# A change to a kernel

A Trainium2 kernel in Tile. Each change is traced through the code before it is run; then its result is given, and at the end why.

## The inputs

From the reference program:

~~~python
D_MODEL = 1024
BATCH = 1
SEQ = 512
DEPTH = 2
N_MIXERS = 2
EPS = 1e-6
ATTN_HEADS = 16
ATTN_KV_HEADS = 4
ATTN_HEAD_DIM = D_MODEL // ATTN_HEADS
ATTN_GROUP = ATTN_HEADS // ATTN_KV_HEADS
WINDOW = 128
BLOCK = 128
ROPE_THETA = 500000.0
ROPE_DIM = ATTN_HEAD_DIM // 4
Q_W = ATTN_HEADS * ATTN_HEAD_DIM
KV_W = ATTN_KV_HEADS * ATTN_HEAD_DIM
MEM_LEN = 256
MEM_HEADS = 4
MEM_HEAD_DIM = 128
MEM_W = MEM_HEADS * MEM_HEAD_DIM
LRU_WIDTH = D_MODEL
LRU_BLOCKS = 8
LRU_BLOCK_DIM = LRU_WIDTH // LRU_BLOCKS
LRU_C = 8.0
CONV_WIDTH = 4
CONV_LEFT = (CONV_WIDTH - 1) // 2
ATTN_IN_W = Q_W + 2 * KV_W + MEM_W
LRU_IN_W = 2 * LRU_WIDTH + MEM_W
MIX_OUT_W = Q_W + MEM_W
D_FF = 4 * D_MODEL
NEG = -1e30
kernel_name = "hybrid_window_gqa_rglru_memxattn_encoder"
_drawn_inputs = setup_inputs
def setup_inputs(seed: int = 0) -> dict:
    key = jax.random.key(seed)
    ks = jax.random.split(key, 24)
    n_attn = (DEPTH + N_MIXERS - 1) // N_MIXERS
    n_lru = DEPTH // N_MIXERS
    f32 = jnp.float32
    def nrm(k, shape, scale):
        return jax.random.normal(k, shape, f32) * scale
    u = jax.random.uniform(ks[20], (n_lru, 2, LRU_WIDTH), f32, minval=0.9, maxval=0.999)
    s = u ** (1.0 / LRU_C)
    lam = jnp.log(s) - jnp.log1p(-s)
    positions = (jnp.arange(SEQ, dtype=jnp.int32)[None, :]
                 + jax.random.randint(ks[21], (BATCH, 1), 0, 1024, dtype=jnp.int32))
    return {
        "x": nrm(ks[0], (BATCH, SEQ, D_MODEL), 1.0),
        "mem": nrm(ks[1], (BATCH, MEM_LEN, D_MODEL), 1.0),
        "positions": positions,
        "mix_norm": 1.0 + nrm(ks[2], (DEPTH, D_MODEL), 0.05),
        "mlp_norm": 1.0 + nrm(ks[3], (DEPTH, D_MODEL), 0.05),
        "mem_norm": 1.0 + nrm(ks[4], (D_MODEL,), 0.05),
        "final_norm": 1.0 + nrm(ks[5], (D_MODEL,), 0.05),
        "w_mem_kv": nrm(ks[6], (DEPTH, D_MODEL, 2 * MEM_W), D_MODEL ** -0.5),
        "w_out": nrm(ks[7], (DEPTH, MIX_OUT_W, D_MODEL), MIX_OUT_W ** -0.5),
        "w_up": nrm(ks[8], (DEPTH, D_MODEL, D_FF), D_MODEL ** -0.5),
        "w_down": nrm(ks[9], (DEPTH, D_FF, D_MODEL), D_FF ** -0.5),
        "attn_w_in": nrm(ks[10], (n_attn, D_MODEL, ATTN_IN_W), D_MODEL ** -0.5),
        "attn_sinks": nrm(ks[11], (n_attn, ATTN_HEADS), 0.5),
        "lru_w_in": nrm(ks[12], (n_lru, D_MODEL, LRU_IN_W), D_MODEL ** -0.5),
        "lru_conv_w": nrm(ks[13], (n_lru, CONV_WIDTH, LRU_WIDTH), CONV_WIDTH ** -0.5),
        "lru_conv_b": nrm(ks[14], (n_lru, LRU_WIDTH), 0.02),
        "lru_wa": nrm(ks[15], (n_lru, 2, LRU_BLOCKS, LRU_BLOCK_DIM, LRU_BLOCK_DIM), LRU_BLOCK_DIM ** -0.5),
        "lru_ba": nrm(ks[16], (n_lru, 2, LRU_WIDTH), 0.02),
        "lru_wx": nrm(ks[17], (n_lru, 2, LRU_BLOCKS, LRU_BLOCK_DIM, LRU_BLOCK_DIM), LRU_BLOCK_DIM ** -0.5),
        "lru_bx": nrm(ks[18], (n_lru, 2, LRU_WIDTH), 0.02),
        "lru_lambda": lam,
    }
def setup_inputs(seed=0):
    import zlib
    import numpy as np
    out = dict(_drawn_inputs(seed))
    spreads = {}
    factors = {'mem_norm': 8.0,
     'attn_sinks': 24.929,
     'lru_ba': 64.0,
     'lru_bx': 61.561,
     'lru_conv_b': 3.362}
    for name, (base, spread) in spreads.items():
        noise = np.random.default_rng([zlib.crc32(name.encode()), seed]).standard_normal(out[name].shape)
        drawn = base * np.exp(spread * noise) if base else spread * noise
        out[name] = __import__('jax').numpy.asarray(drawn.astype(out[name].dtype))
    for name, factor in factors.items():
        out[name] = (out[name] * factor).astype(out[name].dtype)
    return out
~~~

## The kernel

This version passes the check below. Parts that the changes do not touch are left out, as marked.

~~~python
from contextlib import ExitStack
import numpy as np
import concourse.bass as bass
import concourse.tile as tile
from concourse import mybir
from concourse._compat import with_exitstack
F32 = mybir.dt.float32
F32R = mybir.dt.float32r
I32 = mybir.dt.int32
AF = mybir.ActivationFunctionType
ALU = mybir.AluOpType
AX = mybir.AxisListType.X
PSUM = bass.MemoryType.PSUM
EPS = 1e-6
NEG = -1e30
S = 512
M = 256
D = 1024
KD = D // 128
NT = S // 128
MAGIC = 12582912.0
TWO_PI = 2.0 * np.pi
PI_BELOW = 3.141592
N_WTS = 208
C_MIX, C_MLP, C_MEM, C_FIN = 0, 16, 32, 40
C_CW, C_CB, C_BA, C_BX, C_LAM = 48, 80, 88, 104, 120
C_FREQ, C_SIGN, C_HPI, C_END = 136, 137, 138, 139
AHEAD_W = 250
AHEAD_E = 300
AHEAD_R = 60
AHEAD_T = 60
RAWS = 10
FIN_AT = 5
PRODUCTS = (1, 6, 7, 5, 3, 2, 4)
def two_pi_parts():
    parts, rest = [], TWO_PI
    for _ in range(3):
        e = np.floor(np.log2(rest)) - 6
        p = np.floor(rest / 2.0 ** e) * 2.0 ** e
        parts.append(float(p))
        rest -= p
    parts.append(float(np.float32(rest)))
    return parts
@with_exitstack
def trunk(ctx: ExitStack, tc, xT_d, memT_d, wts_d, cols_d, ident_d, mask_d, pos_d, sink_d, outT_d, out_d, order):
    nc = tc.nc
    V, A, T = nc.vector, nc.scalar, nc.tensor
    const = ctx.enter_context(tc.tile_pool(name="const", bufs=1))
    wp = ctx.enter_context(tc.tile_pool(name="wp", bufs=3))
    P = nc.gpsimd
    st = ctx.enter_context(tc.tile_pool(name="st", bufs=2))
    ps_m = ctx.enter_context(tc.tile_pool(name="ps_m", bufs=3, space=PSUM))
    ps_a = ctx.enter_context(tc.tile_pool(name="ps_a", bufs=2, space=PSUM))
    cols = const.tile([128, C_END], F32, name="cols")
    ident = const.tile([128, 128], F32, name="ident")
    ones = const.tile([128, 128], F32, name="ones")
    mask = const.tile([128, 384], F32, name="mask")
    sink = const.tile([128, 16], F32, name="sink")
    nsink = const.tile([128, 16], F32, name="nsink")
    m_bc = const.tile([128, M], F32, name="m_bc")
    m_col = const.tile([128, 2], F32, name="m_col")
    xall = const.tile([128, KD, S], F32, name="xT")
    xT = [xall[:, c] for c in range(KD)]
    def ahead(n):
        return tc.high_priority(offset=n)
    def col(i):
        return cols[:, i:i + 1]
    fetched = []
    def load_w(*key):
        if fetched:
            return split_w(*fetched.pop(0), key)
        return split_w(*fetch_w(), key)
    def fetch_w(pool=None):
        raw = (pool or wp).tile([128, 1024], F32, tag="raw", name="raw")
        nc.sync.dma_start(out=raw, in_=wts_d[fetch_n[0]])
        fetch_n[0] += 1
        return (raw,)
    fetch_n = [0]
    def split_w(raw, key):
        order.append(key)
        h = wp.tile([128, 1024], F32R, tag="wh", name="wh")
        l = wp.tile([128, 1024], F32R, tag="wl", name="wl")
        with ahead(AHEAD_W):
            A.copy(out=h, in_=raw)
            V.tensor_tensor(out=l, in0=raw, in1=h.bitcast(F32), op=ALU.subtract)
        return h, l
    def mm3(out, lhsT, rhs, start, stop):
        T.matmul(out, lhsT=lhsT[0], rhs=rhs[0], start=start, stop=False)
        T.matmul(out, lhsT=lhsT[0], rhs=rhs[1], start=False, stop=False)
        T.matmul(out, lhsT=lhsT[1], rhs=rhs[0], start=False, stop=stop)
    def part(pair, *idx):
        return (pair[(slice(None), 0) + idx], pair[(slice(None), 1) + idx])
    def wcol(w, i, n=128):
        return (w[0][:, i * n:(i + 1) * n], w[1][:, i * n:(i + 1) * n])
    def tok(t):
        return slice(t * 128, (t + 1) * 128)
    def mtile(n=S, name="mm"):
        return ps_m.tile([128, n], F32, tag="mm", name=name)
    def split(dst, src):
        A.copy(out=dst[0], in_=src)
        V.tensor_tensor(out=dst[1], in0=src, in1=dst[0].bitcast(F32), op=ALU.subtract)
    def split_scaled(dst, src, g):
        A.activation(out=dst[0], in_=src, func=AF.Copy, scale=g)
        V.scalar_tensor_tensor(out=dst[1], in0=src, scalar=g, in1=dst[0].bitcast(F32),
                               op0=ALU.mult, op1=ALU.subtract)
    def add_square(acc, src, first):
        if first:
            A.activation(out=acc, in_=src, func=AF.Square)
        else:
            sq = st.tile([128, S], F32, tag="sq", name="sq")[:, :src.shape[-1]]
            A.activation(out=sq, in_=src, func=AF.Square)
            V.tensor_tensor(out=acc, in0=acc, in1=sq, op=ALU.add)
    def rstd_of(acc, n, bc, pool=None):
        with ahead(AHEAD_R):
            r = rstd_cols([acc], n)
            nt = n // 128
            dg = (pool or st).tile([128, 4, 128], F32, tag="dg" if pool else "sq", name="dg")
            for t in range(nt):
                V.tensor_scalar(out=dg[:, t, :], in0=ident, scalar1=r[:, t:t + 1], scalar2=None, op0=ALU.mult)
            pb = ps_a.tile([128, S], F32, tag="pv", name="ps_bc", bufs=1)
            T.matmul(pb[:, :n], lhsT=ones, rhs=dg[:, :nt, :].rearrange("p t c -> p (t c)"), start=True, stop=True)
            A.copy(out=bc, in_=pb[:, :n])
        return r
    def rstd_cols(accs, n):
        nt = n // 128
        ps = ps_a.tile([128, S], F32, tag="pv", name="ps_ss", bufs=1)
        for t in range(nt):
            for i, acc in enumerate(accs):
                T.matmul(ps[:, t:t + 1], lhsT=acc[:, tok(t)], rhs=ones[:, 0:1], start=i == 0, stop=i == len(accs) - 1)
        v = st.tile([128, 4], F32, tag="v", name="v")[:, :nt]
        q = st.tile([128, 4], F32, tag="q", name="q")[:, :nt]
        r = st.tile([128, 4], F32, tag="r", name="r")[:, :nt]
        V.tensor_scalar(out=v, in0=ps[:, :nt], scalar1=1.0 / D, scalar2=EPS, op0=ALU.mult, op1=ALU.add)
        A.activation(out=q, in_=v, func=AF.Sqrt)
        V.reciprocal(out=r, in_=q)
        V.scalar_tensor_tensor(out=q, in0=r, scalar=-0.5, in1=r, op0=ALU.mult, op1=ALU.mult)
        V.tensor_tensor(out=q, in0=q, in1=v, op=ALU.mult)
        V.scalar_tensor_tensor(out=r, in0=q, scalar=1.5, in1=r, op0=ALU.add, op1=ALU.mult)
        return r
    def norm_in(pool, gcol):
        h = []
        acc = st.tile([128, S], F32, tag="acc", name="acc", bufs=1)
        for c in range(KD):
            t = pool.tile([128, 2, S], F32R, tag="h", name="h", bufs=KD)
            split_scaled(part(t), xT[c], col(gcol + c))
            add_square(acc, xT[c], c == 0)
            h.append(t)
        bc = st.tile([128, S], F32, tag="bc", name="bc", bufs=1)
        return h, rstd_of(acc, S, bc), bc
    def norm_full(pool, gcol):
        acc = st.tile([128, S], F32, tag="acc", name="acc", bufs=1)
        for c in range(KD):
            add_square(acc, xT[c], c == 0)
        bc = st.tile([128, S], F32, tag="bc", name="bc", bufs=1)
        rstd_of(acc, S, bc)
        h = []
        for c in range(KD):
            x = st.tile([128, S], F32, tag="sq", name="xn")
            V.scalar_tensor_tensor(out=x, in0=xT[c], scalar=col(gcol + c), in1=bc, op0=ALU.mult, op1=ALU.mult)
            t = pool.tile([128, 2, S], F32R, tag="h", name="h", bufs=KD)
            split(part(t), x)
            h.append(t)
        return h
    def proj(w, h, name):
        ps = mtile(S, name)
        for k in range(KD):
            mm3(ps, wcol(w, k), part(h[k]), k == 0, k == KD - 1)
        return ps
    def add_x(c, ps, cut=slice(0, S)):
        with ahead(AHEAD_E):
            V.tensor_tensor(out=xT[c][:, cut], in0=xT[c][:, cut], in1=ps, op=ALU.add)
    def w_out_group(l, row, o):
        for n2 in range(4):
            w = load_w("o", f"w_out{l}", row, n2 * 256)
            for n in range(2):
                ps = mtile(S, "ps_o")
                for k in range(4):
                    mm3(ps, wcol(w, n * 4 + k), part(o[k]), k == 0, k == 3)
                add_x(n2 * 2 + n, ps)
    def load_mem(pool, bufs=KD):
        raws, hs = [], []
        for c in range(KD):
            raw = pool.tile([128, M], F32, tag="mraw", name="mraw", bufs=bufs)
            nc.sync.dma_start(out=raw, in_=memT_d[c])
            raws.append(raw)
        for c in range(KD):
            t = pool.tile([128, 2, M], F32R, tag="memH", name="memH", bufs=KD)
            split_scaled(part(t), raws[c], col(C_MEM + c))
            hs.append(t)
        return raws, hs
    def mkv_tiles(pool):
        return ([pool.tile([128, 2, M], F32R, tag="mkh", name="mkh", bufs=4) for _ in range(4)],
                [pool.tile([128, 2, S], F32R, tag="mvh", name="mvh", bufs=2) for _ in range(2)])
    def mem_kv(l, pool, memH, mkh, mvh, stats=None, after_load=lambda: None):
        for i in range(4):
            w = load_w("s", f"w_mem{l}", i * 128)
            after_load()
            ps = ps_a.tile([128, M], F32, tag=("sc", "pt")[i % 2], name="ps_mk")
            for k in range(KD):
                mm3(ps, wcol(w, k), part(memH[k]), k == 0, k == KD - 1)
            if i == 0 and stats:
                stats()
            t = pool.tile([128, M], F32, tag="mkf", name="mkf", bufs=2)
            with ahead(AHEAD_E):
                V.tensor_tensor(out=t, in0=ps, in1=m_bc, op=ALU.mult)
            split(part(mkh[i]), t)
        for i in range(2):
            ps = [mtile(256, "ps_mv") for _ in range(2)]
            for half in range(2):
                w = load_w("m", f"w_mem{l}", half * 512, 512 + i * 256)
                after_load()
                for t in range(2):
                    for k in range(4):
                        mm3(ps[t], part(memH[half * 4 + k], tok(t)), wcol(w, k, 256), half == 0 and k == 0,
                            half == 1 and k == 3)
            for t in range(2):
                with ahead(AHEAD_E):
                    split_scaled(part(mvh[t], slice(i * 256, (i + 1) * 256)), ps[t], m_col[:, t:t + 1])
    def mem_attn(pool, w_in, col0, mkh, mvh, h, bc, o, bufs=2):
        for hd in range(4):
            ps = proj(load_w("s", w_in, col0 + hd * 128), h, "ps_mq")
            q = pool.tile([128, 2, S], F32R, tag="mq", name="mq", bufs=2)
            if bc is None:
                split_scaled(part(q), ps, 128.0 ** -0.5)
            else:
                qf = pool.tile([128, S], F32, tag="mqf", name="mqf", bufs=2)
                V.scalar_tensor_tensor(out=qf, in0=ps, scalar=128.0 ** -0.5, in1=bc, op0=ALU.mult, op1=ALU.mult)
                split(part(q), qf)
            p = pool.tile([128, NT, M], F32, tag="mp", name="mp", bufs=2)
            nm = pool.tile([128, NT], F32, tag="mnm", name="mnm", bufs=2)
            sm = pool.tile([128, NT], F32, tag="msm", name="msm", bufs=2)
            for g in range(2):
                sc = ps_a.tile([128, 2, M], F32, tag="sc", name="sc")
                for t2 in range(2):
                    mm3(sc[:, t2, :], part(q, tok(g * 2 + t2)), part(mkh[hd]), True, True)
                V.tensor_reduce(out=nm[:, g * 2:g * 2 + 2], in_=sc, axis=AX, op=ALU.max, negate=True)
                for t2 in range(2):
                    t = g * 2 + t2
                    A.activation(out=p[:, t, :], in_=sc[:, t2, :], func=AF.Exp, bias=nm[:, t:t + 1], scale=1.0,
                                 accum_out=sm[:, t:t + 1])
            V.reciprocal(out=sm, in_=sm)
            for t in range(NT):
                A.activation(out=p[:, t, :], in_=p[:, t, :], func=AF.Copy, scale=sm[:, t:t + 1])
            op = ps_a.tile([128, S], F32, tag="pv", name="pv", bufs=1)
            for m in range(2):
                pt = ps_a.tile([128, S], F32, tag="pt", name="pt")
                for t in range(NT):
                    T.transpose(pt[:, tok(t)], p[:, t, tok(m)], ident)
                ptr = pool.tile([128, 2, S], F32R, tag="mpt", name="mpt", bufs=2)
                split(part(ptr), pt)
                mm3(op, part(mvh[m], tok(hd)), part(ptr), m == 0, m == 1)
            split(part(o[hd]), op)
    class Quad:
        def __init__(self, pool, mat, k0, n0, first=False):
            self.a, self.pool, self.first = {}, pool, first
            self.key = ("q", mat, k0, n0)
        def raw(self, i, j):
            if (i, j) not in self.a:
                t = fetch_w(None if self.first or (i, j) == (0, 1) else self.pool)[0]
                order.append(self.key + (i, j))
                self.a[i, j] = t
            return self.a[i, j]
        def operand(self, i):
            a = self.raw
            if i == 1:
                a(0, 0), a(1, 0), a(1, 1)
                op = split_raw(a(0, 0))
                with ahead(AHEAD_W):
                    P.tensor_tensor(out=a(0, 0), in0=a(0, 0), in1=a(1, 0), op=ALU.add)
                    self.n = self.pool.tile([128, 1024], F32, tag="raw", name="wsum")
                    P.tensor_tensor(out=self.n, in0=a(0, 0), in1=a(1, 1), op=ALU.add)
            elif i == 6:
                op = split_raw(self.n)
                a(0, 1)
                with ahead(AHEAD_W):
                    P.tensor_tensor(out=a(1, 0), in0=a(1, 0), in1=a(1, 1), op=ALU.add)
            elif i == 7:
                op = split_raw(a(0, 0))
            elif i == 5:
                op = split_raw(a(1, 0))
                with ahead(AHEAD_W):
                    P.tensor_tensor(out=self.n, in0=self.n, in1=a(0, 1), op=ALU.add)
            else:
                op = split_raw({3: self.n, 2: a(0, 1), 4: a(1, 1)}[i])
            return op
    def split_raw(raw):
        h = wp.tile([128, 1024], F32R, tag="wh", name="wh")
        l = wp.tile([128, 1024], F32R, tag="wl", name="wl")
        with ahead(AHEAD_W):
            A.copy(out=h, in_=raw)
            V.tensor_tensor(out=l, in0=raw, in1=h.bitcast(F32), op=ALU.subtract)
        return h, l
    def blocks_of(pool):
        return {n: pool.tile([128, 4, 256], F32, tag=f"b{n}", name=f"b{n}", bufs=1) for n in (11, 12, 21, 22, 0)}
    def activations(pool, tag, b, bufs):
        def factor(i, fine=False):
            t = pool.tile([128, 2, 4, 256], F32R, tag=tag, name=tag, bufs=bufs)
            src = b[{1: 11, 6: 0, 7: 12, 5: 11, 3: 22, 2: 21, 4: 0}[i]]
            with ahead(AHEAD_T):
                if i == 4:
                    V.tensor_tensor(out=b[0], in0=b[0], in1=b[21], op=ALU.subtract)
                for k in (((0, 2), (2, 4)) if i == 1 else ((0, 4),)):
                    k = slice(*k)
                    h, l, x = t[:, 0, k], t[:, 1, k], src[:, k]
                    if i == 6:
                        A.activation(out=h, in_=x, func=AF.Copy, scale=-1.0)
                        V.scalar_tensor_tensor(out=l, in0=x, scalar=-1.0, in1=h.bitcast(F32), op0=ALU.mult,
                                               op1=ALU.subtract)
                    else:
                        split((h, l), x)
                if i == 1:
                    V.tensor_tensor(out=b[11], in0=b[11], in1=b[12], op=ALU.subtract)
                    V.tensor_tensor(out=b[0], in0=b[22], in1=b[11], op=ALU.add)
                    V.tensor_tensor(out=b[12], in0=b[22], in1=b[12], op=ALU.subtract)
            return t
        return factor
    def seven(quads, factor, taken):
        x, y, z = {}, {}, {}
        for i in PRODUCTS:
            t = factor(i)
            for q, w in enumerate(quads):
                wh, wl = w.operand(i)
                if i in (1, 2, 7):
                    {1: x, 2: y, 7: z}[i][q] = seven_bank()
                bank = (x if i in (1, 6, 5, 3) else y if i == 2 else z)[q]
                for p in range(2):
                    out = bank[:, p * 256:(p + 1) * 256]
                    for k in range(4):
                        c = slice((p * 4 + k) * 128, (p * 4 + k + 1) * 128)
                        first, last = i in (1, 2, 7) and p == 0 and k == 0, p == 1 and k == 3
                        T.matmul(out, lhsT=wh[:, c], rhs=t[:, 0, k], start=first, stop=False,
                                 skip_group_check=True)
                        T.matmul(out, lhsT=wh[:, c], rhs=t[:, 1, k], start=False, stop=False,
                                 skip_group_check=True)
                        T.matmul(out, lhsT=wl[:, c], rhs=t[:, 0, k], start=False, stop=last,
                                 skip_group_check=True)
                with ahead(AHEAD_E):
                    taken(q, i, bank.rearrange("p (a t) -> p a t", a=2))
    n_bank = [0]
    def seven_bank():
        n_bank[0] += 1
        if n_bank[0] % 5 < 3:
            return mtile(S, "ps_7")
        return ps_a.tile([128, S], F32, tag=("sc", "pt")[n_bank[0] % 2], name="ps_7")
    HALVES = (slice(0, 256), slice(256, 512))
    def mlp(l, extra=None):
        hpm = tc.tile_pool(name=f"hm{l}", bufs=7, side="right")
        hm = hpm.__enter__()
        with tc.tile_pool(name=f"raws{l}", bufs=RAWS) as rp, tc.tile_pool(name=f"mlp{l}", bufs=2) as up:
            b = blocks_of(up)
            acc = st.tile([128, S], F32, tag="acc", name="acc", bufs=1)
            for c in range(KD):
                for t in range(2):
                    A.activation(out=b[(11, 12, 21, 22)[c % 2 * 2 + t]][:, c // 2], in_=xT[c][:, HALVES[t]],
                                 func=AF.Copy, scale=col(C_MLP + 8 * l + c))
                add_square(acc, xT[c], c == 0)
            bc = st.tile([128, S], F32, tag="bc", name="bc", bufs=1)
            make = activations(hm, "h7", b, 7)
            h = {}
            def h_of(i):
                if i not in h:
                    h[i] = make(i)
                    if i == 1:
                        rstd_of(acc, S, bc)
                return h[i]
            def emit_up(g):
                if g == 0:
                    for i in PRODUCTS:
                        h_of(i)
                b.update(blocks_of(up))
                def taken(q, i, bank):
                    k = slice(q * 2, q * 2 + 2)
                    if i in (1, 6):
                        A.copy(out=b[{1: 11, 6: 21}[i]][:, k], in_=bank)
                    elif i == 5:
                        A.copy(out=b[22][:, k], in_=bank)
                        finish(22, k, zs[q], True)
                    elif i == 7:
                        zs[q] = bank
                    else:
                        finish({3: 12, 2: 11, 4: 21}[i], k, bank, i != 3)
                def finish(n, k, bank, more):
                    u = b[n][:, k]
                    if more:
                        V.tensor_tensor(out=u, in0=bank, in1=u, op=ALU.add)
                        bank = u
                    half = bc[:, HALVES[n % 10 - 1]].rearrange("p (o t) -> p o t", o=1).to_broadcast([128, 2, 256])
                    V.scalar_tensor_tensor(out=u, in0=bank, scalar=0.0, in1=half,
                                           op0=ALU.max if n < 20 else ALU.min, op1=ALU.mult)
                    A.activation(out=u, in_=u, func=AF.Square)
                zs = {}
                seven([Quad(rp, f"w_up{l}", 0, g * 8 + q * 4, g + q == 0) for q in range(2)], h_of, taken)
            def emit_down(g):
                def taken(q, i, bank):
                    if i == 7:
                        zs[q] = bank
                    for n in {1: (11,), 6: (21,), 7: (), 5: (22, 220), 3: (12,), 2: (11,), 4: (21,)}[i]:
                        src = bank
                        if n == 220:
                            n, src = 22, zs[q]
                        i0 = q * 4 + n // 10 - 1
                        dst = xall[:, i0:i0 + 3:2, HALVES[n % 10 - 1]]
                        V.tensor_tensor(out=dst, in0=dst, in1=src, op=ALU.add if n < 20 else ALU.subtract)
                zs = {}
                seven([Quad(rp, f"w_down{l}", g * 1024, q * 4) for q in range(2)],
                      activations(up, "u7", b, 2), taken)
            def emit_last():
                with tc.tile_pool(name="last", bufs=4, side="right") as lp:
                    u = {}
                    for n in (11, 21, 12, 22):
                        u[n] = lp.tile([128, 2, 4, 256], F32R, tag="ul", name="ul")
                        for k in range(2):
                            k = slice(2 * k, 2 * k + 2)
                            split((u[n][:, 0, k], u[n][:, 1, k]), b[n][:, k])
                    def down(w, half):
                        ps = mtile(256, "ps_d")
                        for k in range(KD):
                            mm3(ps, wcol(w, k), part(u[(11, 21)[k % 2] + half], k // 2), k == 0, k == KD - 1)
                        return ps
                    acc = st.tile([128, S], F32, tag="acc", name="acc", bufs=1)
                    for c in range(5):
                        w = load_w("s", f"w_down{l}", c * 128, 3 * 1024)
                        for half in range(2):
                            add_x(c, down(w, half), HALVES[half])
                        add_square(acc, xT[c], c == 0)
                    w = [load_w("s", f"w_down{l}", c * 128, 3 * 1024) for c in (5, 6, 7)]
                    for half in range(2):
                        cut = HALVES[half]
                        for c in (5, 6, 7):
                            add_x(c, down(w[c - 5], half), cut)
                            if half == 0 or c < 7:
                                add_square(acc[:, cut], xT[c][:, cut], False)
                        if half == 0:
                            final_first(acc, lp)
                    final_rest(acc, lp)
            for g in range(4):
                emit_up(g)
# ... lines 438 to 441 left out
                if g == 3 and l == 1:
                    emit_last()
                else:
                    emit_down(g)
    def final_first(acc, pool):
        cut = slice(0, 256)
        bc = pool.tile([128, 256], F32, tag="bcf", name="bcf")
        rstd_of(acc[:, cut], 256, bc, pool)
        for c in range(KD):
            V.scalar_tensor_tensor(out=xT[c][:, cut], in0=xT[c][:, cut], scalar=col(C_FIN + c), in1=bc,
                                   op0=ALU.mult, op1=ALU.mult)
            nc.sync.dma_start(out=outT_d[c], in_=xT[c][:, cut])
    def final_rest(acc, pool):
        cut = slice(256, S)
        sq = pool.tile([128, 256], F32, tag="bcf", name="sq7")
        A.activation(out=sq, in_=xT[7][:, cut], func=AF.Square)
        turned = [ps_a.tile([128, S], F32, tag=t, name="ps_out") for t in ("sc", "pt", "sc", "pt")]
        r = None
        for c in range(KD):
            A.activation(out=xT[c][:, cut], in_=xT[c][:, cut], func=AF.Copy, scale=col(C_FIN + c))
            if c == FIN_AT:
                r = rstd_cols([acc[:, cut], sq], 256)
            for t in range(2):
                T.transpose(turned[t * 2 + c // 4][:, tok(c % 4)], xT[c][:, tok(2 + t)], ident)
        for i in range(4):
            t, d = i // 2, i % 2
            o = pool.tile([128, S], F32, tag="fo", name="fo", bufs=4)
            if d == 0:
                A.activation(out=o, in_=turned[i], func=AF.Copy, scale=r[:, t:t + 1])
            else:
                V.tensor_scalar(out=o, in0=turned[i], scalar1=r[:, t:t + 1], scalar2=None, op0=ALU.mult)
            (nc.scalar if d == 0 else nc.sync).dma_start(out=out_d[tok(t), d * S:(d + 1) * S], in_=o)
    nc.gpsimd.memset(ones, 1.0)
    warm = const.tile([128, 1], F32, name="warm")
    A.activation(out=warm, in_=ones[:, 0:1], func=AF.Sqrt)
    nc.sync.dma_start(out=cols, in_=cols_d)
    nc.scalar.dma_start(out=ident, in_=ident_d)
    h_pool = tc.tile_pool(name="hp0", bufs=KD)
    hp = h_pool.__enter__()
    rope_pool = tc.tile_pool(name="ropet", bufs=2)
    rpt = rope_pool.__enter__()
    mkv_pool = tc.tile_pool(name="mkv0", bufs=1)
    kv0 = mkv_pool.__enter__()
    at_a = tc.tile_pool(name="at_a", bufs=1, side="right")
    ap = at_a.__enter__()
    mkh, mvh = mkv_tiles(kv0)
    with tc.tile_pool(name="memp", bufs=1) as mp:
        fetched.append(fetch_w())
        raws, memH = load_mem(mp)
        fetched.extend([fetch_w(), fetch_w()])
        x_left = list(range(KD))
        def load_x():
            if x_left:
                c = x_left.pop(0)
                nc.sync.dma_start(out=xT[c], in_=xT_d[c])
        def mem_stats():
            macc = mp.tile([128, M], F32, tag="macc", name="macc")
            for c in range(KD):
                add_square(macc, raws[c], c == 0)
            V.tensor_copy(out=m_col, in_=rstd_of(macc, M, m_bc))
        mem_kv(0, mp, memH, mkh, mvh, mem_stats, load_x)
    h, rcol, bc = norm_in(hp, C_MIX)
    om = ap.tile([128, 4, 2, S], F32R, tag="om", name="om")
    o_mem = [om[:, j] for j in range(4)]
    ma_pool = tc.tile_pool(name="ma0", bufs=2)
    mem_attn(ma_pool.__enter__(), "attn_in", 1536, mkh, mvh, h, bc, o_mem)
    nc.scalar.dma_start(out=mask, in_=mask_d)
    nc.scalar.dma_start(out=sink, in_=sink_d.partition_broadcast(128))
    V.tensor_scalar(out=nsink, in0=sink, scalar1=-1.0, scalar2=None, op0=ALU.mult)
    ck = rpt.tile([128, S], F32, name="ck", bufs=1)
    sk = rpt.tile([128, S], F32, name="sk", bufs=1)
    with tc.tile_pool(name="rope", bufs=1) as rp:
        posi = rp.tile([128, S], I32, name="posi")
        nc.sync.dma_start(out=posi, in_=pos_d.partition_broadcast(128))
        ang = rp.tile([128, S], F32, name="ang")
        kk = rp.tile([128, S], F32, name="kk")
        V.tensor_copy(out=ang, in_=posi)
        V.tensor_scalar(out=ang, in0=ang, scalar1=col(C_FREQ), scalar2=None, op0=ALU.mult)
        for unit in (4096.0, 1.0):
            V.tensor_scalar(out=kk, in0=ang, scalar1=1.0 / (TWO_PI * unit), scalar2=MAGIC, op0=ALU.mult, op1=ALU.add)
            V.tensor_scalar(out=kk, in0=kk, scalar1=-MAGIC, scalar2=None, op0=ALU.add)
            for p in two_pi_parts():
                V.scalar_tensor_tensor(out=ang, in0=kk, scalar=-p * unit, in1=ang, op0=ALU.mult, op1=ALU.add)
        V.tensor_scalar(out=ang, in0=ang, scalar1=PI_BELOW, scalar2=-PI_BELOW, op0=ALU.min, op1=ALU.max)
        A.activation(out=sk, in_=ang, func=AF.Sin)
        A.activation(out=ck, in_=ang, func=AF.Abs)
        A.activation(out=ck, in_=ck, func=AF.Sin, scale=-1.0, bias=col(C_HPI))
    V.scalar_tensor_tensor(out=sk, in0=sk, scalar=col(C_SIGN), in1=bc, op0=ALU.mult, op1=ALU.mult)
    V.tensor_tensor(out=ck, in0=ck, in1=bc, op=ALU.mult)
    HALF = (slice(0, 64), slice(64, 128))
    swap = [i ^ 8 for i in range(32)]
    ka, vv, qq = {}, {}, {}
    for g in range(2):
        for ab in range(2):
            ka[g, ab] = ap.tile([128, 2, S], F32R, tag="k", name="k", bufs=4)
    for t in range(NT):
        vv[t] = ap.tile([128, 2, 2, 192], F32R, tag="v", name="v", bufs=NT)
        nc.gpsimd.memset(vv[t][:, :, :, 64:128].bitcast(F32), 0.0)
    def rope(ps):
        t = rpt.tile([128, S], F32, tag="rt", name="rt")
        sh = rpt.tile([128, S], F32, tag="rs", name="rs")
        with ahead(AHEAD_E):
            V.tensor_tensor(out=t, in0=ps, in1=ck, op=ALU.mult)
            V.stream_shuffle(out=sh, in_=ps, mask=swap)
        V.tensor_tensor(out=sh, in0=sh, in1=sk, op=ALU.mult)
        V.tensor_tensor(out=t, in0=t, in1=sh, op=ALU.add)
        return t
    for g in range(2):
        t = rope(proj(load_w("s", "attn_in", 1024 + g * 128), h, "ps_k"))
        for ab in range(2):
            k, s = ka[g, ab], HALF[ab]
            for to in HALF:
                A.copy(out=k[to, 0], in_=t[s])
            for to in HALF:
                V.tensor_tensor(out=k[to, 1], in0=t[s], in1=k[s, 0].bitcast(F32), op=ALU.subtract)
    wv = [load_w("m", "attn_in", half * 512, 1280) for half in range(2)]
    for t in range(NT):
        ps = mtile(256, "ps_v")
        for k in range(KD):
            mm3(ps, part(h[k], tok(t)), wcol(wv[k // 4], k % 4, 256), k == 0, k == KD - 1)
        src = ps.rearrange("p (g a e) -> p g a e", g=2, a=2)
        for g in range(2):
            dst = [vv[t][:, i, g, :].rearrange("p (a e) -> p a e", a=3)[:, 0:3:2, :] for i in range(2)]
            with ahead(AHEAD_E):
                split_scaled(dst, src[:, g], rcol[:, t:t + 1])
    ma_pool.__exit__(None, None, None)
    mkv_pool.__exit__(None, None, None)
    at_b = tc.tile_pool(name="at_b", bufs=1, side="right")
    qp = at_b.__enter__()
    for g in range(2):
        for j in range(4):
            t = rope(proj(load_w("s", "attn_in", (g * 4 + j) * 128), h, "ps_q"))
            qq[g, j] = qp.tile([128, 2, S], F32R, tag="q", name="q", bufs=8)
            for ab in range(2):
                s, q = HALF[ab], qq[g, j][:, ab]
                A.copy(out=q[s], in_=t[s])
                V.tensor_tensor(out=q[HALF[1 - ab]], in0=t[s], in1=q[s].bitcast(F32), op=ALU.subtract)
    rope_pool.__exit__(None, None, None)
    h_pool.__exit__(None, None, None)
    def win_attn(g, pool, o):
        for n in range(NT):
            k0, k1 = max(0, n - 1), min(NT, n + 2)
            nk = (k1 - k0) * 128
            m0 = (k0 - n + 1) * 128
            op = ps_a.tile([128, S], F32, tag="pv", name="pv", bufs=1)
            for ab in range(2):
                p = pool.tile([128, 4, 384], F32, tag="p", name="p", bufs=3)
                nm = pool.tile([128, 4], F32, tag="nm", name="nm", bufs=3)
                sm = pool.tile([128, 4], F32, tag="sm", name="sm", bufs=3)
                dn = pool.tile([128, 4], F32, tag="dn", name="dn", bufs=3)
                c0 = g * 8 + ab * 4
                for j in range(4):
                    sc = ps_a.tile([128, S], F32, tag="sc", name="sc")[:, :nk]
# ... lines 595 to 597 left out
                    V.tensor_tensor_reduce(out=p[:, j, :nk], in0=sc, in1=mask[:, m0:m0 + nk],
                                           scale=-0.125, scalar=nsink[:, c0 + j:c0 + j + 1], op0=ALU.add, op1=ALU.min,
                                           accum_out=nm[:, j:j + 1])
                    A.activation(out=p[:, j, :nk], in_=p[:, j, :nk], func=AF.Exp, bias=nm[:, j:j + 1], scale=-1.0,
                                 accum_out=sm[:, j:j + 1])
                V.tensor_tensor(out=dn, in0=sink[:, c0:c0 + 4], in1=nm, op=ALU.add)
# ... lines 604 to 612 left out
                for kb in range(k0, k1):
                    pt = ps_a.tile([128, S], F32, tag="pt", name="pt")
                    for j in range(4):
                        T.transpose(pt[:, tok(j)], p[:, j, tok(kb - k0)], ident)
                    ptr = pool.tile([128, 2, S], F32R, tag="ptr", name="ptr", bufs=3)
# ... lines 618 to 622 left out
    at_c = tc.tile_pool(name="at_c", bufs=1, side="right")
    cp = at_c.__enter__()
    with tc.tile_pool(name="wa", bufs=2) as wa:
        o = [None, None]
        o[0] = cp.tile([128, 4, 2, S], F32R, name="o0")
        win_attn(0, wa, o[0])
        o[1] = cp.tile([128, 4, 2, S], F32R, name="o1")
# ... lines 630 to 636 left out
    mkv_pool = tc.tile_pool(name="mkv1", bufs=1, side="right")
    mem_pool = tc.tile_pool(name="memp1", bufs=1, side="right")
    mem1 = []
    def memory1():
        kv1 = mkv_pool.__enter__()
        mp = mem_pool.__enter__()
        mem1.extend([mkv_tiles(kv1), mp, load_mem(mp, 4)[1]])
    mlp(0, memory1)
    (mkh, mvh), mp, memH = mem1
    h_pool = tc.tile_pool(name="hp1", bufs=KD)
    hp = h_pool.__enter__()
    lo = tc.tile_pool(name="lo", bufs=KD)
# ... lines 649 to 652 left out
    o_mem = [lop.tile([128, 2, S], F32R, tag="o", name="om") for _ in range(4)]
    with tc.tile_pool(name="mem1", bufs=1) as m1:
        mem_attn(m1, "lru_in", 2048, mkh, mvh, h, None, o_mem)
    mkv_pool.__exit__(None, None, None)
    lr = tc.tile_pool(name="lr", bufs=2)
    lp = lr.__enter__()
    lam = cols[:, C_LAM:C_LAM + 16]
    sp4, sp8, ta, tb, te = [lp.tile([128, 16], F32, name=n, bufs=1) for n in ("sp4", "sp8", "ta", "tb", "te")]
    V.tensor_scalar(out=ta, in0=lam, scalar1=-1.0, scalar2=None, op0=ALU.mult)
    V.tensor_tensor(out=tb, in0=lam, in1=ta, op=ALU.min)
    A.activation(out=te, in_=tb, func=AF.Exp)
    V.tensor_scalar(out=tb, in0=te, scalar1=2.0, scalar2=None, op0=ALU.add)
    V.reciprocal(out=tb, in_=tb)
    V.tensor_tensor(out=te, in0=te, in1=tb, op=ALU.mult)
    V.tensor_tensor(out=tb, in0=te, in1=te, op=ALU.mult)
    V.memset(sp4, 1.0 / 19)
    for i in range(8, -1, -1):
        V.tensor_tensor(out=sp4, in0=sp4, in1=tb, op=ALU.mult)
        V.tensor_scalar(out=sp4, in0=sp4, scalar1=1.0 / (2 * i + 1), scalar2=None, op0=ALU.add)
    V.tensor_tensor(out=sp4, in0=sp4, in1=te, op=ALU.mult)
    V.tensor_scalar(out=sp4, in0=sp4, scalar1=2.0, scalar2=None, op0=ALU.mult)
    V.tensor_scalar(out=ta, in0=ta, scalar1=0.0, scalar2=None, op0=ALU.max)
    V.tensor_tensor(out=ta, in0=ta, in1=sp4, op=ALU.add)
    V.tensor_scalar(out=sp4, in0=ta, scalar1=4.0, scalar2=None, op0=ALU.mult)
    V.tensor_scalar(out=sp8, in0=ta, scalar1=-8.0, scalar2=None, op0=ALU.mult)
    rt, it, tt, xcs, xhs, hs, o_l = {}, {}, {}, {}, {}, {}, {}
    def xb_pair(c2):
        for c in (c2, c2 + 1):
            ps = proj(load_w("s", "lru_in", c * 128), h, "ps_xb")
            xc = xcs[c] = lp.tile([128, S], F32, tag="xc", name="xc", bufs=4)
# ... lines 683 to 689 left out
            xhs[c] = lp.tile([128, 2, S], F32R, tag="xh", name="xh", bufs=4)
            split(part(xhs[c]), xc)
    def lru_pair(c2):
        cs = (c2, c2 + 1)
        wg = load_w("g", c2)
        for e, c in enumerate(cs):
            rt[c] = lp.tile([128, 2, S], F32, tag="rt", name="rt", bufs=3)
            it[c] = lp.tile([128, 2, S], F32, tag="it", name="it", bufs=3)
            tt[c] = lp.tile([128, 2, S], F32, tag="tt", name="tt", bufs=3)
            for d in range(2):
                for b, (dst, bias) in enumerate(((rt[c], C_BA), (it[c], C_BX))):
                    pg = ps_a.tile([128, S], F32, tag=("sc", "pt")[b], name="ps_g")
# ... lines 702 to 713 left out
        for c in cs:
# ... lines 715 to 724 left out
            hs[c] = lp.tile([128, S], F32, tag="hs", name="hs", bufs=4)
            V.tensor_tensor(out=hs[c], in0=rt[c][:, 0, :], in1=rt[c][:, 1, :], op=ALU.add)
    def gate_pair(c2):
        for c in (c2, c2 + 1):
            ps = proj(load_w("s", "lru_in", 1024 + c * 128), h, "ps_gt")
            gl = lp.tile([128, S], F32, tag="gl", name="gl")
            A.activation(out=gl, in_=ps, func=AF.Gelu_apprx_tanh)
            V.tensor_tensor(out=gl, in0=gl, in1=hs[c], op=ALU.mult)
            o_l[c] = lop.tile([128, 2, S], F32R, tag="o", name="ol")
            split(part(o_l[c]), gl)
# ... lines 735 to 744 left out
    mlp(1)
def pack_weights(order, mats, lru_wa, lru_wx):
    out = np.empty((len(order), 128, 1024), np.float32)
    for i, key in enumerate(order):
# ... lines 749 to 766 left out
def pack_cols(mix_norm, mlp_norm, mem_norm, final_norm, conv_w, conv_b, ba, bx, lam):
    freq, sign, half_pi = np.zeros((3, 128), np.float32)
    inv = (500000.0 ** (-2.0 * np.arange(8) / 16)).astype(np.float32)
    half_pi[:] = np.pi / 2
    for p in range(128):
        if p % 64 < 16:
            freq[p] = inv[p % 8]
            sign[p] = -1.0 if p % 64 < 8 else 1.0
    rows = [a.reshape(-1, 128) for a in (mix_norm, mlp_norm, mem_norm, final_norm, conv_w, conv_b, ba, bx, lam)]
    return np.ascontiguousarray(np.concatenate(rows + [freq[None], sign[None], half_pi[None]], 0).T)
def kernel(x, mem, positions, mix_norm, mlp_norm, mem_norm, final_norm, w_mem_kv, w_out, w_up, w_down, attn_w_in,
# ... lines 778 to 804 left out
    args = [nc.dram_tensor(n, a.shape, mybir.dt.from_np(a.dtype), kind="ExternalInput").ap() for n, a in arrays.items()]
    outs = [nc.dram_tensor(n, sh, F32, kind="ExternalOutput").ap()
            for n, sh in (("outT", (8, 128, 256)), ("out", (256, 1024)))]
    order = []
# ... lines 809 to 813 left out
    first, rest = r.results[0]["outT"], r.results[0]["out"]
    return np.concatenate([first.reshape(1024, 256).T, rest], 0)[None]
~~~

## The check

Each version is built for the chip and then run in the instruction-level simulator with its race detector on. The run must end, and the outputs must be finite and agree with the reference within bounds. A version can fail by a data race, a semaphore race, a deadlock, NaN or inf, wrong values, a read of memory that it has not written, or a refusal by the build. The simulator fills memory that was never written with NaN and refuses most reads of bytes that still belong to an earlier tile. Tile gives a tile its slot at its first write; tiles of one tag take their slots in the order in which the code first writes them, while other ready work may be reordered; a deadlock over slots is found when the kernel is built.

## Change 1, to the kernel above

~~~diff
--- before.py
+++ after.py
@@ -21,7 +21,7 @@
 MAGIC = 12582912.0
 TWO_PI = 2.0 * np.pi
 PI_BELOW = 3.141592
-N_WTS = 208
+N_WTS = 298
 C_MIX, C_MLP, C_MEM, C_FIN = 0, 16, 32, 40
 C_CW, C_CB, C_BA, C_BX, C_LAM = 48, 80, 88, 104, 120
 C_FREQ, C_SIGN, C_HPI, C_END = 136, 137, 138, 139
@@ -29,7 +29,7 @@
 AHEAD_E = 300
 AHEAD_R = 60
 AHEAD_T = 60
-RAWS = 10
+RAWS = 9
 FIN_AT = 5
 PRODUCTS = (1, 6, 7, 5, 3, 2, 4)
 def two_pi_parts():
@@ -46,7 +46,7 @@
     nc = tc.nc
     V, A, T = nc.vector, nc.scalar, nc.tensor
     const = ctx.enter_context(tc.tile_pool(name="const", bufs=1))
-    wp = ctx.enter_context(tc.tile_pool(name="wp", bufs=3))
+    wp = ctx.enter_context(tc.tile_pool(name="wp", bufs=4))
     P = nc.gpsimd
     st = ctx.enter_context(tc.tile_pool(name="st", bufs=2))
     ps_m = ctx.enter_context(tc.tile_pool(name="ps_m", bufs=3, space=PSUM))
@@ -71,7 +71,7 @@
             return split_w(*fetched.pop(0), key)
         return split_w(*fetch_w(), key)
     def fetch_w(pool=None):
-        raw = (pool or wp).tile([128, 1024], F32, tag="raw", name="raw")
+        raw = (pool or wp).tile([128, 1024], F32, tag="raw", name="raw", bufs=RAWS if pool else 2)
         nc.sync.dma_start(out=raw, in_=wts_d[fetch_n[0]])
         fetch_n[0] += 1
         return (raw,)
@@ -254,44 +254,40 @@
         def __init__(self, pool, mat, k0, n0, first=False):
             self.a, self.pool, self.first = {}, pool, first
             self.key = ("q", mat, k0, n0)
-        def raw(self, i, j):
-            if (i, j) not in self.a:
-                t = fetch_w(None if self.first or (i, j) == (0, 1) else self.pool)[0]
-                order.append(self.key + (i, j))
-                self.a[i, j] = t
-            return self.a[i, j]
+        def load(self, *parts):
+            t = fetch_w(None if (parts[0] == (0, 0) if self.first else parts == ((0, 1),)) else self.pool)[0]
+            order.append(self.key + parts[0])
+            if len(parts) > 1:
+                P.dma_start(out=t, in_=wts_d[fetch_n[0]], accum_op=ALU.add)
+                fetch_n[0] += 1
+                order.append(self.key + parts[1])
+            return t
         def operand(self, i):
-            a = self.raw
-            if i == 1:
-                a(0, 0), a(1, 0), a(1, 1)
-                op = split_raw(a(0, 0))
-                with ahead(AHEAD_W):
-                    P.tensor_tensor(out=a(0, 0), in0=a(0, 0), in1=a(1, 0), op=ALU.add)
-                    self.n = self.pool.tile([128, 1024], F32, tag="raw", name="wsum")
-                    P.tensor_tensor(out=self.n, in0=a(0, 0), in1=a(1, 1), op=ALU.add)
-            elif i == 6:
-                op = split_raw(self.n)
-                a(0, 1)
-                with ahead(AHEAD_W):
-                    P.tensor_tensor(out=a(1, 0), in0=a(1, 0), in1=a(1, 1), op=ALU.add)
-            elif i == 7:
-                op = split_raw(a(0, 0))
-            elif i == 5:
-                op = split_raw(a(1, 0))
-                with ahead(AHEAD_W):
-                    P.tensor_tensor(out=self.n, in0=self.n, in1=a(0, 1), op=ALU.add)
-            else:
-                op = split_raw({3: self.n, 2: a(0, 1), 4: a(1, 1)}[i])
+            a = self.a
+            with ahead(AHEAD_W):
+                if i == 1:
+                    a[11], a["s3"] = self.load((0, 0)), self.load((0, 0), (1, 0))
+                    a[22] = self.load((1, 1))
+                    a["n"] = self.pool.tile([128, 1024], F32, tag="raw", name="wsum")
+                    V.tensor_tensor(out=a["n"], in0=a["s3"], in1=a[22], op=ALU.add)
+                elif i == 6:
+                    a["s1"], a[12] = self.load((1, 0), (1, 1)), self.load((0, 1))
+                op = split_raw(a[{1: 11, 6: "n", 7: "s3", 5: "s1", 3: "n", 2: 12, 4: 22}[i]])
+                if i == 6:
+                    V.tensor_tensor(out=a["n"], in0=a["n"], in1=a[12], op=ALU.add)
             return op
     def split_raw(raw):
         h = wp.tile([128, 1024], F32R, tag="wh", name="wh")
         l = wp.tile([128, 1024], F32R, tag="wl", name="wl")
-        with ahead(AHEAD_W):
-            A.copy(out=h, in_=raw)
-            V.tensor_tensor(out=l, in0=raw, in1=h.bitcast(F32), op=ALU.subtract)
+        A.copy(out=h, in_=raw)
+        V.tensor_tensor(out=l, in0=raw, in1=h.bitcast(F32), op=ALU.subtract)
         return h, l
     def blocks_of(pool):
-        return {n: pool.tile([128, 4, 256], F32, tag=f"b{n}", name=f"b{n}", bufs=1) for n in (11, 12, 21, 22, 0)}
+        b = {0: pool.tile([128, 4, 256], F32, tag="b0", name="b0", bufs=1)}
+        for j in (1, 2):
+            b[j] = pool.tile([128, 2, 4, 256], F32, tag=f"b{j}", name=f"b{j}", bufs=1)
+            b[j * 10 + 1], b[j * 10 + 2] = b[j][:, 0], b[j][:, 1]
+        return b
     def activations(pool, tag, b, bufs):
         def factor(i, fine=False):
             t = pool.tile([128, 2, 4, 256], F32R, tag=tag, name=tag, bufs=bufs)
@@ -350,18 +346,18 @@
             b = blocks_of(up)
             acc = st.tile([128, S], F32, tag="acc", name="acc", bufs=1)
             for c in range(KD):
-                for t in range(2):
-                    A.activation(out=b[(11, 12, 21, 22)[c % 2 * 2 + t]][:, c // 2], in_=xT[c][:, HALVES[t]],
-                                 func=AF.Copy, scale=col(C_MLP + 8 * l + c))
                 add_square(acc, xT[c], c == 0)
             bc = st.tile([128, S], F32, tag="bc", name="bc", bufs=1)
+            rstd_of(acc, S, bc)
+            for c in range(KD):
+                two = [a.rearrange("p (t s) -> p t s", t=2) for a in (xT[c], bc)]
+                V.scalar_tensor_tensor(out=b[c % 2 + 1][:, :, c // 2], in0=two[0], scalar=col(C_MLP + 8 * l + c),
+                                       in1=two[1], op0=ALU.mult, op1=ALU.mult)
             make = activations(hm, "h7", b, 7)
             h = {}
             def h_of(i):
                 if i not in h:
                     h[i] = make(i)
-                    if i == 1:
-                        rstd_of(acc, S, bc)
                 return h[i]
             def emit_up(g):
                 if g == 0:
@@ -384,9 +380,7 @@
                     if more:
                         V.tensor_tensor(out=u, in0=bank, in1=u, op=ALU.add)
                         bank = u
-                    half = bc[:, HALVES[n % 10 - 1]].rearrange("p (o t) -> p o t", o=1).to_broadcast([128, 2, 256])
-                    V.scalar_tensor_tensor(out=u, in0=bank, scalar=0.0, in1=half,
-                                           op0=ALU.max if n < 20 else ALU.min, op1=ALU.mult)
+                    A.activation(out=u, in_=bank, func=AF.Relu, scale=1.0 if n < 20 else -1.0)
                     A.activation(out=u, in_=u, func=AF.Square)
                 zs = {}
                 seven([Quad(rp, f"w_up{l}", 0, g * 8 + q * 4, g + q == 0) for q in range(2)], h_of, taken)
@@ -488,7 +482,7 @@
     with tc.tile_pool(name="memp", bufs=1) as mp:
         fetched.append(fetch_w())
         raws, memH = load_mem(mp)
-        fetched.extend([fetch_w(), fetch_w()])
+        fetched.append(fetch_w())
         x_left = list(range(KD))
         def load_x():
             if x_left:
~~~

### Trace

1. The hunks, in order:
 - `N_WTS` goes from 208 to 298, and `RAWS` from 10 to 9.
 - Pool `wp` goes from 3 to 4 buffers. `fetch_w` gives tag `raw` 2 slots in `wp` and 9 in the `raws{l}` pool.
 - `Quad.raw` becomes `load`, with an accumulating GpSimd DMA. `operand` is rewritten, its adds into `n` move from GpSimd to VectorE, and `split_raw` loses its own `ahead`.
 - `blocks_of` merges 11/12 into `b1` and 21/22 into `b2`, [128,2,4,256] each.
 - `mlp` normalises before the products, and `rstd_of` leaves `h_of`.
 - `finish` uses Relu on ScalarE without `bc`.
 - The prefetch holds two raws instead of three.

2. Weight count. The quads number 8 up plus 8 down in layer 0, and 8 plus 6 in layer 1, so 30. Each used 4 blocks (120). Now `load` is called with (0,0); (0,0),(1,0); (1,1); (1,0),(1,1); (0,1), which is 7 blocks, so 210. The rest: memory 16, memory queries 8, k/v/q 12, attention w_out 12, LRU 20, LRU w_out 12, last down 8, so 88. 88+120=208 and 88+210=298, as the constants say.

3. Does `order` stay aligned with `fetch_n`? In `load`, `fetch_w` takes index n, then `order.append(self.key + parts[0])`. The accumulate reads `wts_d[fetch_n[0]]`, increments, and appends `parts[1]`. `fetched` has two entries, popped by the first two `load_w` calls of `mem_kv`; the third fetches index 2. The keys have the old form. `pack_weights` is partly left out, so how it handles a repeated key is unseen; it fills one row per entry of `order`.

4. Weight algebra. Before: s3 = a00+a10, n = s3+a11, s1 = a10+a11, then n += a01 after product 5. Now `s3` and `s1` come from accumulation, and `a["n"] = s3 + a[22]` where 22 is part (1,1). Product 6 splits `n`, and only afterwards in code does `V.tensor_tensor(out=a["n"], in0=a["n"], in1=a[12], ...)` run, so Tile's WAR edge keeps the old `n` for the split. Product 3 reads the new `n`; 7, 5, 2 and 4 read s3, s1, (0,1) and (1,1). The operands match.

5. Accumulating DMA. The sync DMA writes `t`; then `P.dma_start(out=t, ..., accum_op=ALU.add)` reads and rewrites it. The Trainium skill's DMA page allows accumulate only from GpSimd, and warns that another access to the same bytes must be finished by its semaphore. It is on GpSimd, both sides are F32, and a row has 1024 elements, below the CCE limit of 2048. The two writes hit the same tile, so Tile's WAW edge puts a completion wait between them. The readers, `n`'s add and `split_raw`, come later in code and depend on the accumulate. No unordered pair is left.

6. Slots of `raw` in `raws{l}`, 9. Ordinary pair: q0 writes 11, s3, 22, n; its `split_raw` then ends 11. q1 writes 11', s3', 22', n', so 7 are live at n'. Product 6 adds s1 and s1' while s3, 22, n and their twins live: 8 live. At the next pair all are dead in code order. First pair: q0 has 11 and s3 in `wp` and 22, n, s1, 12 in the pool; q1 has s3', 22', n', s1' after 11' dies. The peak is again 8. The `wsum` tile takes the pool's default of `RAWS`, the same 9.

7. Slots of `raw` in `wp`, 2. First quad: 11 and s3 fill both. Then 12' of q1 at product 6 needs one: 11 is split and dead, s3 lives to product 7, so 2 are live. In a later pair 12 and 12' live from product 6 to product 2, again two. No `load_w` is written inside `seven`. In `emit_last` three splits are held in `wh`/`wl`, which have 4 slots, and each raw dies at its split. Every release depends on earlier code only, so no slot cycle arises even with `ahead` around the loads.

8. Merged blocks. `b[1][:, :, c // 2]` is [128,2,256]; even c writes 11/12, odd c 21/22, as the old index `(11,12,21,22)[c%2*2+t]` did. `two` splits `xT[c]` and `bc` into halves of 256. `bc` is written whole by `rstd_of(acc, S, bc)` just before. In `emit_up`, 11 and 21 are written by products 1 and 6, 22 at 5, 12 at 3. `emit_down` writes `b[0]` in `factor(1)` before product 6 reads it. New `b1`/`b2` tiles wait for the previous `emit_down`, whose reads all precede them in code. Holding 12 until 11 is done can only delay.

9. Normalisation. Inputs now carry gain and rstd. Old: (max or min of bank and 0) times bc, squared. New: Relu(bank) or Relu(-bank), squared; for n of 20 and over the stored value is the negative, and the square is equal. For n=12, `A.activation(out=u, in_=bank, func=AF.Relu...)` reads PSUM and writes SBUF, which ScalarE may do. The other cases are in place on `u` with identical patterns.

10. Space. In `mlp`, `wp` grows 4 KiB and the raw pool shrinks 4 KiB; the blocks stay 20 KiB. Elsewhere `wp` costs 4 KiB more. In bytes with 32 B padding: const 20736, wp 40960, st 8384, together 70080.
 - Rope peak: plus hp0 32768, ropet 12288, mkv0 16384, at_a 45056, ma0 28800, rope 6144 gives 211520. The limit is about 208 KiB, so about 1,300 remain.
 - Window attention: 70080 + at_a 45056 + at_b 32768 + at_c 32768 + `wa` (18432+288+12288) gives 211680, with about 1,200 left. Part of `win_attn` is left out.
 - LRU: 70080 + hp1 32768 + lo 32768 + lr 74048 gives 209664, with about 3,200 left. Parts of `xb_pair` and `lru_pair` are left out.
 - `mlp`: 70080 + 57344 + 36864 + 36864 gives 201152.
 
 The printed tiles fit everywhere. The Trainium skill's SBUF page gives 208 KiB only as an approximate figure.

11. Neighbours. The GpSimd adds are gone with their readers redirected. VectorE's new adds take two SBUF inputs both starting at partition 0, so the mixed-quadrant hang does not apply. PSUM tags and `seven_bank` are untouched; `rstd_of` uses `pv` in the same sequence as before.

12. Weighing. No fault was found. The riskiest new access is the accumulating DMA into `s3` and `s1`, closed by `P.dma_start(out=t, ...)` writing the same tile as the sync DMA, which Tile orders. What remains is the thin space margin in window attention and LRU with lines unseen. The expectation is that it passes; a refusal for space is the next possibility.

Verdict before the run: it passes the check (chance of passing: 82 in 100).

### Result

The version passed the check.

## Why change 1 passed

A near version deadlocked:

~~~text
DeadlockException: Deadlock detected!
Tile raw_3112 (needed by I-3113, InstDMACopy from kernel.py::75) is waiting for a slot of tag 'raw' (without tag= or offset=, a tile's tag is its name) of pool 'wp' (bufs=2); all of that tag's slots are held by raw_3001, raw_3077.
Tile wsum_3506 (needed by I-3507, InstTensorTensor from kernel.py::272) is waiting for a slot of tag 'raw' of pool 'raws0' (bufs=9); all of that tag's slots are held by raw_3040, raw_3460, raw_3462, raw_3465, raw_3499, raw_3501, raw_3504, wsum_3042, wsum_3467.
If the tiles on a line above must be live at the same time, raise bufs= for their tag or give some of them another tag.
[cut]
~~~

From that version to this one:

~~~diff
--- before.py
+++ after.py
@@ -256,5 +256,5 @@
             self.key = ("q", mat, k0, n0)
         def load(self, *parts):
-            t = fetch_w(None if self.first or parts == ((0, 1),) else self.pool)[0]
+            t = fetch_w(None if (parts[0] == (0, 0) if self.first else parts == ((0, 1),)) else self.pool)[0]
             order.append(self.key + parts[0])
             if len(parts) > 1:
~~~

The change leaves tag `raw` of `wp` two slots, and `Quad` fills them from long-lived blocks. The place that could most easily have broken is the first pair of quads. The rule comes from the setup and the message: once all slots of a tag are held, a tile gets one only when an earlier one of its tag is released, and tiles of one tag are first written in code order.

In the near version `self.first` sent all five loaded tiles of the first quad to `wp`. Part (1,1) is read until product 4 and (0,1) until product 2. The second quad's (0,1) then needs a slot, and product 3 of that quad needs it first. Releasing the first quad's (0,1) takes the product 2 split, whose `wh` slot comes after that product 3 split. The cycle closes.

The message fits: `raw_3112` waits while `raw_3001` and `raw_3077` hold `wp`, likely (1,1) and the first quad's (0,1). Behind it `wsum_3506` waits; of the nine holders, `raw_3040` and `wsum_3042` are likely left from the stalled second quad.

The condition `parts[0] == (0, 0) if self.first` puts only 11 and `s3` in `wp`. Block 11 dies at product 1, so the second quad's (0,1) takes its slot.

On a chip. No chip run of this version is shown, and a pass in the simulator leaves that open.

The trace in hindsight. The forecast was right. Step 7 decided it: it placed only 11 and `s3` of the first quad in `wp`, and gave the second quad's (0,1) the slot of the dead 11. Step 6's peak of 8 against 9 slots recounts. The counts 88 and 298 and the byte sums of step 10 also recount. The pass settles the doubts about space and about how `pack_weights` treats repeated keys, which rested on left-out lines, for the build and the simulator only. Step 12 named the accumulating DMA as the riskiest access, but the near version broke over slots.

To carry over. When a weight loader is moved to a pool tag with fewer slots, list each tile by its last reader and check that every new tile's slot is freed by a read that does not itself wait, through another tag's write order, on that new tile.
